# A change to a kernel

A Trainium2 kernel in Tile. Each change is traced through the code before it is run; then its result is given, and at the end why.

## The inputs

From the reference program:

~~~python
D_MODEL = 1024
BATCH = 1
SEQ = 512
DEPTH = 1
DEC_BATCH = 1
DEC_SEQ = 64
PAST_LEN = 512
CHUNK = 64
N_HEADS = 16
KV_HEADS = 4
HEAD_DIM = 64
GROUP = N_HEADS // KV_HEADS
WINDOW = 128
N_WIN_CHUNKS = WINDOW // CHUNK
BAND = WINDOW + CHUNK
CONV_W = 31
D_CONV = D_MODEL
D_FF = ((8 * D_MODEL // 3 + 255) // 256) * 256
NUM_BUCKETS = 32
MAX_DISTANCE = 128
EPS = 1e-6
NEG = -1e30
Q_W = N_HEADS * HEAD_DIM
KV_W = KV_HEADS * HEAD_DIM
IN_W = Q_W + 2 * KV_W + 2 * D_CONV + 2 * D_MODEL
kernel_name = "chunk_causal_hybrid_swa_conformer_step"
_drawn_inputs = setup_inputs
def setup_inputs(seed: int = 0) -> dict:
    key = jax.random.key(seed)
    ks = jax.random.split(key, 32)
    f32 = jnp.float32
    nrm = lambda k, s, sc: jax.random.normal(k, s, f32) * sc
    return {
        "x_prompt": nrm(ks[0], (BATCH, SEQ, D_MODEL), 1.0),
        "x_sample": nrm(ks[1], (DEC_BATCH, DEC_SEQ, D_MODEL), 1.0),
        "cache_k": nrm(ks[2], (DEPTH, DEC_BATCH, WINDOW, KV_HEADS, HEAD_DIM), 1.0),
        "cache_v": nrm(ks[3], (DEPTH, DEC_BATCH, WINDOW, KV_HEADS, HEAD_DIM), 1.0),
        "cache_conv": nrm(ks[4], (DEPTH, DEC_BATCH, CONV_W - 1, D_CONV), 0.5),
        "c_prompt": nrm(ks[5], (BATCH, D_MODEL), 1.0),
        "c_sample": nrm(ks[6], (DEC_BATCH, D_MODEL), 1.0),
        "rel_table": nrm(ks[7], (NUM_BUCKETS, N_HEADS), 0.5),
        "w_ada": nrm(ks[8], (DEPTH, D_MODEL, 6 * D_MODEL), 0.5 * D_MODEL ** -0.5),
        "b_ada": nrm(ks[9], (DEPTH, 6 * D_MODEL), 0.01),
        "norm1_g": 1.0 + nrm(ks[10], (DEPTH, D_MODEL), 0.02),
        "norm2_g": 1.0 + nrm(ks[11], (DEPTH, D_MODEL), 0.02),
        "w_in": nrm(ks[12], (DEPTH, D_MODEL, IN_W), D_MODEL ** -0.5),
        "sink": nrm(ks[13], (DEPTH, N_HEADS), 0.5),
        "w_attn_out": nrm(ks[14], (DEPTH, Q_W, D_MODEL), Q_W ** -0.5),
        "dw_w": nrm(ks[15], (DEPTH, CONV_W, D_CONV), CONV_W ** -0.5),
        "dw_b": nrm(ks[16], (DEPTH, D_CONV), 0.01),
        "conv_ln_g": 1.0 + nrm(ks[17], (DEPTH, D_CONV), 0.02),
        "conv_ln_b": nrm(ks[18], (DEPTH, D_CONV), 0.01),
        "w_conv_out": nrm(ks[19], (DEPTH, D_CONV, D_MODEL), D_CONV ** -0.5),
        "w_out": nrm(ks[20], (DEPTH, D_MODEL, D_MODEL), D_MODEL ** -0.5),
        "w_ffn_up": nrm(ks[21], (DEPTH, D_MODEL, 2 * D_FF), D_MODEL ** -0.5),
        "w_ffn_down": nrm(ks[22], (DEPTH, D_FF, D_MODEL), D_FF ** -0.5),
        "final_g": 1.0 + nrm(ks[23], (D_MODEL,), 0.02),
    }
def setup_inputs(seed=0):
    import zlib
    import numpy as np
    out = dict(_drawn_inputs(seed))
    spreads = {}
    factors = {'rel_table': 5.102,
     'b_ada': 3.868,
     'norm1_g': 2.773,
     'norm2_g': 8.0,
     'sink': 64.0,
     'dw_b': 8.0,
     'conv_ln_g': 23.231,
     'conv_ln_b': 46.683,
     'final_g': 8.078}
    for name, (base, spread) in spreads.items():
        noise = np.random.default_rng([zlib.crc32(name.encode()), seed]).standard_normal(out[name].shape)
        drawn = base * np.exp(spread * noise) if base else spread * noise
        out[name] = __import__('jax').numpy.asarray(drawn.astype(out[name].dtype))
    for name, factor in factors.items():
        out[name] = (out[name] * factor).astype(out[name].dtype)
    return out
~~~

## The kernel

This version passes the check below. Parts that the changes do not touch are left out, as marked.

~~~python
import math
from contextlib import ExitStack, contextmanager
import numpy as np
import concourse.bass as bass
import concourse.tile as tile
from concourse import mybir
from concourse._compat import with_exitstack
from concourse.masks import make_identity
F32 = mybir.dt.float32
BF16 = mybir.dt.bfloat16
F32R = mybir.dt.float32r
AF = mybir.ActivationFunctionType
ALU = mybir.AluOpType
PSUM = bass.MemoryType.PSUM
DRAM = bass.MemoryType.DRAM
P = 128
D = 1024
KT = D // P
NS = 64
NP = 512
NT = NS + NP
CA = 320
CB = NT - CA
HALF = ((0, CA), (CA, NT))
SEG = (((0, NS, 1), (NS, CA, 0)), ((CA, NT, 0),))
NCH = NT // 64
DFF = 2816
FT = DFF // P
CW = 31
HIST = CW - 1
ZW = HIST + NS + HIST + NP
YW = NT + HIST
EPS = 1e-6
WINDOW = 128
BAND = WINDOW + 64
NB_KEYS = WINDOW + NT
NBLK = NB_KEYS // 64
V_N1, V_N2, V_NF, V_LG, V_LB, V_DB, V_BA, V_DW, V_SK, V_CT = 0, 8, 16, 24, 32, 40, 48, 96, 344, 352
V_W = 368
SH1, SC1, GT1, SH2, SC2, GT2 = 0, 8, 16, 24, 32, 40
N_EARLY = 4
SIDE = 5
LOADS = (0, -1, 1, 2, 3, -2, 4, 5, 6, 7)
ROW_SH = (0,)
COL_SH = tuple(k for k in range(KT) if k not in ROW_SH)
ENG = mybir.EngineType
TAPS = [2, 1, 1]
N_GLU = [("g", i) if s == 0 else ("a", i) for i in range(8) for s in range(2)]
N_P0 = [("v", 0), ("k", 0)] + [("q", i) for i in range(4)]
N_P1 = [("v", 1), ("k", 1)] + [("q", 4 + i) for i in range(4)]
N_GA = [("ga", i) for i in range(8)]
N_GB = [("gb", i) for i in range(8)]
N_IN = N_GLU + N_P0 + N_P1 + N_GB[:N_EARLY] + N_GA + N_GB[N_EARLY:]
@with_exitstack
def layer_kernel(ctx: ExitStack, tc: tile.TileContext, a):
    nc = tc.nc
    cp = ctx.enter_context(tc.tile_pool(name="cp", bufs=1))
    ps = ctx.enter_context(tc.tile_pool(name="ps", bufs=1, space=PSUM))
    dr = ctx.enter_context(tc.tile_pool(name="dr", bufs=1, space=DRAM))
    def sb(shape, tag, dt=F32, bufs=1):
        return cp.tile(shape, dt, tag=tag, name=tag, bufs=bufs)
    def bank(tag):
        return ps.tile([P, 512], F32, tag=tag, name=tag)
    def bank2(tag):
        return ps.tile([P, 2, 512], F32, tag=tag, name=tag)
# ... lines 66 to 70 left out
    for g in range(2):
        t = sb([P, D], f"kv{2 + g}")
        (nc.vector if g else nc.gpsimd).memset(t, 0.0)
        nc.sync.dma_start(out=t[0:1], in_=a["crow"][:, D * g : D * g + D])
        crow.append(t)
    ident = sb([P, P], "ident")
    make_identity(nc, ident)
# ... lines 78 to 86 left out
    nc.vector.memset(epsc, EPS)
    def rstd_rows(out, sqs, n, mk, whole=True):
        c = {CA: 80, CB: 128}[n]
        m = n // c
        st = out[:c, 504 : 504 + m]
        rs = sb([P, 4], "rs", bufs=2)[:c, :m]
        dgs = []
        def zero():
            nc.tensor.matmul(st, lhsT=one1[:, :c], rhs=zc[0:1].to_broadcast([1, m]), start=True, stop=False)
        def add(sq, last):
            for j in range(m):
                nc.tensor.matmul(
                    st[:, j : j + 1], lhsT=sq[:, j * c : j * c + c], rhs=ones[:, 0:1], start=False, stop=last and j == m - 1
                )
        def root():
            nc.scalar.activation(out=rs, in_=st, func=AF.Sqrt, bias=epsc[:c])
            nc.vector.reciprocal(out=rs, in_=rs)
            dg = mk()[:c, :n].rearrange("p (j x) -> p j x", x=c)
            dgs.append(dg)
            for j in range(m):
                if j % 2:
                    nc.scalar.activation(out=dg[:, j], in_=ident[:c, :c], func=AF.Copy, scale=rs[:, j : j + 1])
                else:
                    nc.vector.tensor_scalar(out=dg[:, j], in0=ident[:c, :c], scalar1=rs[:, j : j + 1], scalar2=None, op0=ALU.mult)
        def spread():
            for j in range(m):
                nc.tensor.matmul(out[:, j * c : j * c + c], lhsT=one[:c], rhs=dgs[0][:, j], start=True, stop=True)
            return out[:, :n]
# ... lines 115 to 117 left out
        for i, sq in enumerate(sqs):
# ... lines 119 to 121 left out
    def shift_split(x, o, hi, lo, f, h):
        for s0, s1, g in SEG[h]:
            xs = x[:, s0 - o : s1 - o]
            nc.scalar.activation(out=hi[:, s0:s1], in_=xs, func=AF.Identity, bias=ada[:, f, g : g + 1])
            nc.vector.scalar_tensor_tensor(
                out=lo[:, s0:s1], in0=xs, scalar=ada[:, f, g : g + 1], in1=hi[:, s0:s1].bitcast(F32),
                op0=ALU.add, op1=ALU.subtract,
            )
    def vcol(o, i):
        return vec[:, o + i : o + i + 1]
# ... lines 132 to 141 left out
    DCH = ((0, 8), (8, 16), (16, 22))
# ... lines 143 to 146 left out
    for i, (key, _, nk) in enumerate(chunks):
# ... lines 148 to 153 left out
    RAW, SPL = 3, 4
    hold = {}
    def load_raw():
        i = state["raw"]
        key, src, nk = chunks[i]
        t = sb([P, KT, P], "wraw", bufs=RAW)
        nc.sync.dma_start(out=t[:, :nk], in_=src)
        raws[i] = t
        state["raw"] = i + 1
    def split_unit():
        i, key, k0, n = units[state["unit"]]
# ... lines 165 to 173 left out
        nc.scalar.copy(out=hi, in_=src)
        nc.gpsimd.tensor_sub(out=lo, in0=src, in1=hi.bitcast(F32))
        split[key, k0] = (hi, lo)
        state["unit"] += 1
    def weights(key, ahead=2):
        while state["unit"] <= min(len(units) - 1, last_unit[key] + ahead):
            split_unit()
        while state["raw"] < min(len(chunks), units[last_unit[key]][0] + 1 + RAW):
            load_raw()
        def w(k, whole=False):
            hi, lo = split[key, k // 4 * 4]
            return hi.rearrange("p k n -> p (k n)") if whole else (hi[:, k % 4], lo[:, k % 4])
        return w
    def mm3(out, w, k, xh, xl, first, last):
        hi, lo = w(k)
        nc.tensor.matmul(out, lhsT=hi, rhs=xh, start=first, stop=False)
        nc.tensor.matmul(out, lhsT=hi, rhs=xl, start=False, stop=False)
        nc.tensor.matmul(out, lhsT=lo, rhs=xh, start=False, stop=last)
    mmtags = {"l": ["m0", "m1"], "i": 0}
    def mmbank():
        l = mmtags["l"]
        mmtags["i"] += 1
        return bank(l[mmtags["i"] % len(l)])
    def gemm(key, xs, halves=(0, 1)):
        out = []
        for h in halves:
            w = weights(key, 1 + h)
            b = mmbank()
            n = HALF[h][1] - HALF[h][0]
            for k in range(KT):
                xh, xl = xs(k, h)
                mm3(b[:, :n], w, k, xh, xl, k == 0, k == KT - 1)
            out.append(b[:, :n])
        return out
    with tc.tile_pool(name="sp", bufs=1) as sp:
        def st(shape, tag, dt=F32, bufs=1):
            return sp.tile(shape, dt, tag=tag, name=tag, bufs=bufs)
# ... lines 211 to 224 left out
        def load_first(k0):
            for i in range(SIDE):
                nc.sync.dma_start(out=raws[i][:, k0 : k0 + 4], in_=a["w_in"][i][:, k0 : k0 + 4])
        def in_pair(tags):
            return tuple(sb([P, 4, P], t, F32R) for t in tags)
        def in_kv(j):
            t = sb([P, 2, 4, P], f"kv{j}", F32R)
            return t[:, 0], t[:, 1]
# ... lines 233 to 251 left out
        FULL = ((0, NS, 1), (NS, NT, 0))
        cdram = dr.tile([2, D], F32, tag="cdram", name="cdram")
# ... lines 254 to 260 left out
        ssum = sb([P, NT], "gbr0")
        rstd = sb([P, NT], "gbr2")
        def ada_cols(out, wt, cbt, dumps, gs=(0, 1)):
            for g in gs:
                nc.vector.scalar_tensor_tensor(
                    out=dumps[g], in0=wt, scalar=1.0, in1=cbt[:, g], op0=ALU.mult, op1=ALU.mult,
                    accum_out=out[:, g : g + 1],
                )
        def scales(which, src, bias, norm, k0, k1):
            for k in range(k0, k1):
                nc.vector.scalar_tensor_tensor(
                    out=sc_a[:, which, k], in0=src[:, k], scalar=bias[:, k : k + 1],
                    in1=vcol(norm, k).to_broadcast([P, 2]), op0=ALU.add, op1=ALU.mult,
                )
        def ada_col(k, i0, i1):
            if k in ROW_SH:
                return
            for i in range(i0, i1):
                nc.tensor.matmul(
                    cols[:, 2 * k : 2 * k + 2], lhsT=wat[k][1][:, i], rhs=ct[:, i], start=i == 0, stop=i == KT - 1
                )
        def make_t(k):
            for s0, s1, g in FULL:
                nc.vector.scalar_tensor_tensor(
                    out=xt[k][:, s0:s1], in0=xt[k][:, s0:s1], scalar=sc_a[:, 0, k, g : g + 1],
                    in1=rstd[:, s0:s1], op0=ALU.mult, op1=ALU.mult,
                )
        def shift(k):
            f = SH1 + k
            src = cols[:, 2 * k : 2 * k + 2]
            if k in ROW_SH:
                src = ada[:, f]
                ada_cols(src, wat[k][1], cb, dumps)
            nc.vector.tensor_scalar_add(out=ada[:, f], in0=src, scalar1=vcol(V_BA, f))
        def make_h(k):
            f = SH1 + k
            make_t(k)
            for s0, s1, g in FULL:
                nc.scalar.activation(
                    out=hh[k][:, s0:s1], in_=xt[k][:, s0:s1], func=AF.Identity, bias=ada[:, f, g : g + 1]
                )
            for s0, s1, g in FULL:
                nc.vector.scalar_tensor_tensor(
                    out=hl[k][:, s0:s1], in0=xt[k][:, s0:s1], scalar=ada[:, f, g : g + 1],
                    in1=hh[k][:, s0:s1].bitcast(F32), op0=ALU.add, op1=ALU.subtract,
                )
# ... lines 307 to 319 left out
        with tc.manual_schedule(engines={ENG.PE, ENG.DVE, ENG.Activation, ENG.Pool}):
            nc.scalar.activation(out=ct, in_=vec[:, V_CT : V_CT + 16].rearrange("p (k g) -> p k g", g=2), func=AF.Silu)
            nc.vector.tensor_scalar_add(out=bsc, in0=vec[:, V_BA + SC1 : V_BA + SC1 + 8], scalar1=1.0)
            def broadcast(g):
                t = bank2("cva" if g else "sa")
                for j in range(2):
                    nc.tensor.matmul(
                        t[:, j], lhsT=one, rhs=crow[g][:, 512 * j : 512 * j + 512], start=True, stop=True
                    )
                nc.scalar.activation(out=cb[:, g], in_=t.rearrange("p a b -> p (a b)"), func=AF.Silu)
# ... lines 330 to 350 left out
            def keep_up(n):
                for _ in range(n):
                    nc.tensor.matmul(idle, lhsT=zr.to_broadcast([P, P]), rhs=zr.to_broadcast([P, 512]), start=True, stop=True)
            keep_up(6)
            parts_ = [rstd_rows(outs[h], None, c1 - c0, lambda h=h: sb([P, CA], f"gbr{1 - h}" if h else "lsum"), False) for h, (c0, c1) in enumerate(HALF)]
# ... lines 356 to 363 left out
            for h, (c0, c1) in enumerate(HALF):
                nc.scalar.copy(out=rstd[:, c0:c1], in_=parts_[h][2]())
                split_unit()
                if h == 0:
# ... lines 368 to 374 left out
            keep_up(6)
            cva = bank2("cva")
            acc_a = [bank("m0"), bank("m1"), bank("s2"), cva[:, 0], cva[:, 1]]
            acc_b = [tails[:, j // 2, CB * (j % 2) : CB * (j % 2) + CB] for j in range(4)]
            accs = [[acc_a[t][:, :CA], acc_b[t] if t < len(acc_b) else None] for t in range(SIDE)]
            for k in range(KT):
                n = k + 1
                if n < KT:
# ... lines 383 to 385 left out
                    make_h(n)
                between = [(lambda i=i: ada_col(k + 2, i, i + 1)) for i in range(KT)] if k + 2 < KT else []
                for i in range(3):
                    kpass(k, i)
                for _ in range({1: 3, 2: 2}.get(k, 0)):
                    split_unit()
        nc.sync.dma_start(out=cdram.rearrange("g d -> (g d)").unsqueeze(0), in_=cb[0:1].rearrange("p g d -> p (g d)"))
    def hx(k, h):
        c0, c1 = HALF[h]
        return hh[k][:, c0:c1], hl[k][:, c0:c1]
    zt = [sb([P, ZW], f"z{i}") for i in range(8)]
    cc = sb([P, 8, HIST], "gbr1")
    nc.sync.dma_start(out=cc, in_=a["ccT"])
    for i in range(8):
        nc.gpsimd.tensor_copy(out=zt[i][:, 0:HIST], in_=cc[:, i])
        nc.gpsimd.memset(zt[i][:, HIST + NS : 2 * HIST + NS], 0.0)
    ncv = sb([P, 8, 2, HIST], "ncv")
    mid = ctx.enter_context(ExitStack())
    ap_ = mid.enter_context(tc.tile_pool(name="ap", bufs=1))
    def at(shape, tag, dt=F32, bufs=1):
        return ap_.tile(shape, dt, tag=tag, name=tag, bufs=bufs)
    Z_P = 2 * HIST + NS
    sgs = {}
    def evac_g(h, b):
        c0, c1 = HALF[h]
        if h == 0:
            sgs[0] = at([P, NT], "sv")
        nc.scalar.activation(out=sgs[0][:, c0:c1], in_=b, func=AF.Sigmoid)
    def evac_a(i, h, b):
        z, s = zt[i], sgs[0]
        if h == 0:
            nc.vector.tensor_mul(out=z[:, HIST : HIST + NS], in0=b[:, :NS], in1=s[:, :NS])
            nc.vector.tensor_mul(out=z[:, Z_P : Z_P + CA - NS], in0=b[:, NS:CA], in1=s[:, NS:CA])
            nc.gpsimd.tensor_copy(out=ncv[:, i, 1], in_=z[:, NS : NS + HIST])
        else:
            nc.vector.tensor_mul(out=z[:, Z_P + CA - NS : ZW], in0=b, in1=s[:, CA:NT])
            nc.gpsimd.tensor_copy(out=ncv[:, i, 0], in_=z[:, ZW - HIST : ZW])
            if i:
                pending.append(i)
    pending, active = [], []
    cvtags = {"l": ["cva", "sa"]}
    def run_bg(n):
        for _ in range(n):
            while pending and len(active) < len(cvtags["l"]):
                used = [c[2] for c in active]
                tag = [t for t in cvtags["l"] if t not in used]
                if not tag:
                    break
                active.append([pending.pop(0), 0, tag[0]])
            if not active:
                return
            c = active.pop(0)
            conv_tap(*c)
            c[1] += 1
            if c[1] < CW:
                active.append(c)
    cvt = {}
    done = []
    def conv_done(i, acc):
        nc.scalar.copy(out=zt[i][:, 0:NS], in_=acc[:, 0:NS])
        nc.scalar.copy(out=zt[i][:, NS:NT], in_=acc[:, NS + HIST : YW])
        done.append(i)
        if len(done) == 2:
            ln["sum"] = sb([P, NT], "lsum")
            nc.gpsimd.tensor_add(out=ln["sum"], in0=zt[done[0]][:, :NT], in1=zt[i][:, :NT])
        elif len(done) > 2:
            nc.gpsimd.tensor_add(out=ln["sum"], in0=ln["sum"], in1=zt[i][:, :NT])
    ln = {}
    def conv_tap(i, j, tag):
        if j == 0:
            cvt[i] = bank2(tag)
        acc = cvt[i].rearrange("p a b -> p (a b)")[:, :YW]
        src = zt[i][:, j : j + YW]
        w = vcol(V_DW, i * CW + j)
        if j == 0:
            nc.vector.tensor_scalar(out=acc, in0=src, scalar1=w, scalar2=vcol(V_DB, i), op0=ALU.mult, op1=ALU.add)
        else:
            nc.vector.scalar_tensor_tensor(out=acc, in0=src, scalar=w, in1=acc, op0=ALU.mult, op1=ALU.add)
        if j == CW - 1:
            conv_done(i, acc)
    pbg = []
    def run_pbg(n):
        for _ in range(min(n, len(pbg))):
            pbg.pop(0)()
    def pool_tap(i, j):
        src = zt[i][:, j : j + YW]
        w = vcol(V_DW, i * CW + j)
        if j == 0:
            cvt[i] = sb([P, YW], "gbr0")
            nc.scalar.activation(out=cvt[i], in_=src, func=AF.Identity, scale=w, bias=vcol(V_DB, i))
            return
        t = at([P, YW], ("ph", "pl")[j % 2])
        nc.scalar.activation(out=t, in_=src, func=AF.Copy, scale=w)
        nc.gpsimd.tensor_add(out=cvt[i], in0=cvt[i], in1=t)
        if j == CW - 1:
            conv_done(i, cvt[i])
# ... lines 482 to 485 left out
    rb = bank("s2")
    nc.tensor.matmul(rb[0:16, 0:256], lhsT=tab, rhs=oneh, start=True, stop=True)
    rbs = at([16, 255], "bias1", bufs=2)
    nc.scalar.mul(rbs, rb[0:16, 0:255], -1.0)
    rbd = dr.tile([16, 64 * 255], F32, tag="rbd", name="rbd")
    nc.sync.dma_start(
        out=rbd.rearrange("h (q r) -> h q r", r=255),
        in_=rbs.unsqueeze(1).to_broadcast([16, 64, 255]),
    )
    pbg.extend([(lambda t=t: pool_tap(0, t)) for t in range(CW)])
    for t in range(SIDE):
        for h in range(2):
            if accs[t][h] is None:
                continue
            if t % 2:
                evac_a(t // 2, h, accs[t][h])
            else:
                evac_g(h, accs[t][h])
    def proj(kind, i, halves=(0, 1)):
        for h in halves:
            b = gemm(("in", N_IN.index((kind, i))), hx, (h,))[0]
            if kind == "g":
                evac_g(h, b)
            elif kind == "a":
                evac_a(i, h, b)
            elif kind == "k":
                evac_k(i, h, b)
            elif kind == "v":
                evac_v(i, h, b)
            elif kind == "q":
                evac_q(i, h, b)
            else:
                j = i // 2 if kind == "ga" else gbs(i)
                if h == 0 and i % 2 == 0 and (kind == "ga" or i >= N_EARLY):
                    sigs[j] = sb([P, 2, NT], f"kv{j}")
                c0, c1 = HALF[h]
                o = sigs[j][:, i % 2, c0:c1] if j in sigs else None
                if kind == "gb" and i < N_EARLY:
                    if h == 0:
                        gbr[i] = sb([P, YW], f"gbr{i}") if i < 3 else at([P, NT], "sv")
                    nc.scalar.copy(out=gbr[i][:, c0:c1], in_=b)
                elif kind == "ga":
                    nc.scalar.copy(out=o, in_=b)
                else:
                    nc.scalar.activation(out=o, in_=b, func=AF.Sigmoid)
    sigs, gbr = {}, {}
    def gbs(i):
        return 4 + (i // 2 + 2) % 4
    mmtags["l"] = ["m0", "m1", "s2", "s3"]
    proj(*N_GLU[SIDE - 1], (1,))
    for t in N_GLU[SIDE:]:
        proj(*t)
        run_bg(7)
        run_pbg(3)
    ko = sb([P, 2, 192], "ko")
    vo = sb([P, 2, 192], "vo")
    ckv = sb([P, 2, 2, P], "ckv")
    nc.sync.dma_start(out=ckv, in_=a["ckv"])
    nc.sync.dma_start(out=a["o_cache"], in_=a["ckv_tail"])
    qh = [sb([P, NCH, 4, 64], f"qa{p}", F32R) for p in range(2)]
    ql = [sb([P, NCH, 4, 64], f"qa{2 + p}", F32R) for p in range(2)]
    kh, kl, vh, vl = ([None, None] for _ in range(4))
    nsink = at([P, 8], "nsink")
    nc.vector.tensor_scalar_mul(nsink, vec[:, V_SK : V_SK + 8], -1.0)
    def load_bias(p):
        out = []
        for u in range(2):
            t = at([P, 2, BAND], f"bias{u}", bufs=2)
            for i in range(2):
                for s in range(2):
                    hd = (2 * p + s) * 4 + 2 * u + i
                    src = rbd[hd, 63 : 63 + 254 * 64].rearrange("(q r) -> q r", r=254)[:, :BAND]
                    nc.sync.dma_start(out=t[64 * i : 64 * i + 64, s], in_=src)
            out.append(t)
        return out
    def kv_store(p):
        kh[p] = sb([P, 2, NB_KEYS], f"kv{4 * p}", F32R)
        kl[p] = sb([P, 2, NB_KEYS], f"kv{4 * p + 1}", F32R)
        vh[p] = sb([P, NBLK, P], f"kv{4 * p + 2}", F32R)
        vl[p] = sb([P, NBLK, P], f"kv{4 * p + 3}", F32R)
        for t in (kh[p], kl[p]):
            nc.gpsimd.memset(t[0:64, 1].bitcast(F32), 0.0)
            nc.gpsimd.memset(t[64:128, 0].bitcast(F32), 0.0)
        for t in (vh[p], vl[p]):
            nc.gpsimd.memset(t[0:64, :, 64:128].bitcast(F32), 0.0)
            nc.gpsimd.memset(t[64:128, :, 0:64].bitcast(F32), 0.0)
        put_k(p, ckv[:, 0, p], 0)
        put_v(p, ckv[:, 1, p].rearrange("p (j d) -> p j d", d=64), 0, 2, compact=True)
    def put_k(p, src, c0):
        n = src.shape[-1]
        for s in range(2):
            r = slice(64 * s, 64 * s + 64)
            dst = kh[p][r, s, c0 : c0 + n]
            nc.scalar.copy(out=dst, in_=src[r])
            nc.vector.tensor_sub(out=kl[p][r, s, c0 : c0 + n], in0=src[r], in1=dst.bitcast(F32))
    def put_v(p, src, b0, n, compact=False):
        for s in range(2):
            r = slice(64 * s, 64 * s + 64)
            x = src[r] if compact else src[r, :, 64 * s : 64 * s + 64]
            dst = vh[p][r, b0 : b0 + n, 64 * s : 64 * s + 64]
            nc.scalar.copy(out=dst, in_=x)
            nc.vector.tensor_sub(out=vl[p][r, b0 : b0 + n, 64 * s : 64 * s + 64], in0=x, in1=dst.bitcast(F32))
    def evac_kv_out(t, p, h, b):
        if h == 0:
            nc.scalar.copy(out=t[:, p, 0:64], in_=b[:, 0:64])
        else:
            nc.scalar.copy(out=t[:, p, 64:192], in_=b[:, CB - 128 : CB])
    def evac_k(p, h, b):
        put_k(p, b, WINDOW + HALF[h][0])
        evac_kv_out(ko, p, h, b)
    vds = {}
    def evac_v(p, h, b):
        if h == 0:
            vds[0] = at([P, NCH, 2, 64], "sv")
        vd = vds[0]
        c0, c1 = HALF[h][0] // 64, HALF[h][1] // 64
        nc.scalar.copy(
            out=vd[:, c0:c1],
            in_=b.rearrange("p (c t) -> p c t", t=64).unsqueeze(2).to_broadcast([P, c1 - c0, 2, 64]),
        )
        evac_kv_out(vo, p, h, b)
        for c in range(c0, c1, 4):
            late.append(lambda c=c, n=min(4, c1 - c): turn_v(p, vd, c, n))
    late = []
    def turn_v(p, vd, c, n):
        t = bank("s3")
        for x in range(n):
            nc.tensor.transpose(t[:, x * P : (x + 1) * P], vd[:, c + x].rearrange("p a b -> p (a b)"), ident)
        put_v(p, t[:, : n * P].rearrange("p (c x) -> p c x", x=P), 2 + c, n)
    def evac_q(j, h, b):
        p, i = j // 4, j % 4
        c0, c1 = HALF[h]
        src = b.rearrange("p (c t) -> p c t", t=64)
        dh = qh[p][:, c0 // 64 : c1 // 64, i]
        nc.scalar.activation(out=dh, in_=src, func=AF.Copy, scale=-0.125)
        nc.vector.scalar_tensor_tensor(
            out=ql[p][:, c0 // 64 : c1 // 64, i], in0=src, scalar=-0.125, in1=dh.bitcast(F32),
            op0=ALU.mult, op1=ALU.subtract,
        )
    def chunk_range(ch):
        b0 = 0 if ch == 0 else max(3, ch)
        j0 = 0 if ch <= 0 else max(0, 3 - ch)
        return b0, j0
    biases, sps, probs, pts = {}, {}, {}, {}
    def scores(p, ch, u):
        b0, j0 = chunk_range(ch)
        n = (3 - j0) * 64
        o = j0 * 64
        s = bank("s2")
        sv = s[:, : 2 * n].rearrange("p (s k) -> p s k", s=2)
        k0 = b0 * 64
        lh = qh[p][:, ch, 2 * u : 2 * u + 2].rearrange("p a b -> p (a b)")
        ll = ql[p][:, ch, 2 * u : 2 * u + 2].rearrange("p a b -> p (a b)")
        nc.tensor.matmul(sv, lhsT=lh, rhs=kh[p][:, :, k0 : k0 + n], start=True, stop=False)
        nc.tensor.matmul(sv, lhsT=ll, rhs=kh[p][:, :, k0 : k0 + n], start=False, stop=False)
        nc.tensor.matmul(sv, lhsT=lh, rhs=kl[p][:, :, k0 : k0 + n], start=False, stop=True)
        nm = at([P, 2], "nm", bufs=4)
        den = at([P, 2], "den", bufs=4)
        e = at([P, 2, BAND + 1], f"e{u}")
        nc.vector.tensor_copy(out=e[:, :, BAND], in_=nsink[:, 4 * p + 2 * u : 4 * p + 2 * u + 2])
        for x in range(2):
            c = 4 * p + 2 * u + x
            nc.vector.tensor_tensor_reduce(
                out=e[:, x, o:BAND], in0=sv[:, x], in1=biases[p][u][:, x, o:BAND], scale=1.0,
                scalar=nsink[:, c : c + 1], op0=ALU.add, op1=ALU.min, accum_out=nm[:, x : x + 1],
            )
            nc.scalar.activation(
                out=e[:, x, o:], in_=e[:, x, o:], func=AF.Exp, scale=-1.0,
                bias=nm[:, x : x + 1], accum_out=den[:, x : x + 1],
            )
        probs[u] = (e, den)
    def normalise(p, ch, u):
        _, j0 = chunk_range(ch)
        e, den = probs[u]
        pn = at([P, 3, 2, 64], "pn", bufs=2)
        nc.vector.reciprocal(out=den, in_=den)
        for x in range(2):
            nc.gpsimd.tensor_scalar(
                out=pn[:, j0:3, x], in0=e[:, x, j0 * 64 : BAND].rearrange("p (j t) -> p j t", t=64),
                scalar1=den[:, x : x + 1], scalar2=0.0, op0=ALU.mult, op1=ALU.add,
            )
        probs[u] = pn
    def transposes(p, ch, u):
        _, j0 = chunk_range(ch)
        if u == 0:
            pts[0] = bank2("sa").rearrange("p a b -> p (a b)")[:, : 3 * 256].rearrange("p (j u x) -> p j u x", u=2, x=P)
        for j in range(j0, 3):
            nc.tensor.transpose(pts[0][:, j, u], probs[u][:, j].rearrange("p a b -> p (a b)"), ident)
    def parts(ch):
        _, j0 = chunk_range(ch)
        pt = pts[0]
        ph = at([P, 3, 2, P], "ph", F32R)
        pl = at([P, 3, 2, P], "pl", F32R)
        nc.scalar.copy(out=ph[:, j0:3], in_=pt[:, j0:3])
        nc.vector.tensor_sub(out=pl[:, j0:3], in0=pt[:, j0:3], in1=ph[:, j0:3].bitcast(F32))
        return ph, pl
    def values(p, ch, ph, pl):
        b0, j0 = chunk_range(ch)
        o = bank("s3")[:, :256]
        for j in range(j0, 3):
            blk = b0 + j - j0
            hi = ph[:, j].rearrange("p u x -> p (u x)")
            lo = pl[:, j].rearrange("p u x -> p (u x)")
            nc.tensor.matmul(o, lhsT=vh[p][:, blk], rhs=hi, start=j == j0, stop=False)
            nc.tensor.matmul(o, lhsT=vh[p][:, blk], rhs=lo, start=False, stop=False)
            nc.tensor.matmul(o, lhsT=vl[p][:, blk], rhs=hi, start=False, stop=j == 2)
        src = o.rearrange("p (i t) -> p i t", t=64)
        nc.scalar.copy(out=qh[p][:, ch], in_=src)
        nc.vector.tensor_sub(out=ql[p][:, ch], in0=src, in1=qh[p][:, ch].bitcast(F32))
    kv_store(0)
    kv_store(1)
    mmtags["l"] = ["m0", "m1", "s2"]
    for t in N_P0:
        proj(*t)
        if late and t[0] != "v":
            late.pop(0)()
        run_bg(6)
        run_pbg(2)
    mmtags["l"] = ["m0", "m1"]
    cvtags["l"] = ["cva"]
    while any(c[2] == "sa" for c in active):
        run_bg(1)
    run_pbg(len(pbg))
    fill = [(kind, i, (h,)) for kind, i in N_P1 + N_GB[:N_EARLY] + N_GA for h in range(2)]
    for p in range(2):
        biases[p] = load_bias(p)
    steps = [(p, ch, u) for p in range(2) for ch in range(NCH) for u in range(2)]
    rest = [j for j, st_ in enumerate(steps) if st_[2]]
    free = len(steps) - len(fill)
    gaps = [rest[(2 * j + 1) * len(rest) // (2 * free)] for j in range(free)]
    pv = {}
    with tc.manual_schedule(engines={ENG.PE, ENG.DVE, ENG.Activation, ENG.Pool}):
        for j, (p, ch, u) in enumerate(steps):
            last = steps[j - 1] if j else None
            job = fill.pop(0) if j not in gaps else None
            if job:
                weights(("in", N_IN.index(job[:2])), 1 + job[2][0])
            scores(p, ch, u)
            run_bg(TAPS[0])
            normalise(p, ch, u)
            if job:
                proj(*job)
            run_bg(TAPS[1 + u])
            if late and j > 1 and u == 0:
                late.pop(0)()
            if last:
                transposes(*last)
                if last[2]:
                    pv[0] = last[:2] + parts(last[1])
            if u == 1 and j > 1:
                values(*pv.pop(0))
        proj("gb", N_EARLY, (0,))
        transposes(*steps[-1])
        pv[0] = steps[-1][:2] + parts(steps[-1][1])
        proj("gb", N_EARLY, (1,))
        values(*pv.pop(0))
    for i in range(N_EARLY):
        j = gbs(i)
        if i % 2 == 0:
            sigs[j] = sb([P, 2, NT], f"kv{j}")
        nc.scalar.activation(out=sigs[j][:, i % 2], in_=gbr[i][:, :NT], func=AF.Sigmoid)
    nc.sync.dma_start(out=a["o_k"], in_=ko)
    nc.sync.dma_start(out=a["o_v"], in_=vo)
    nc.sync.dma_start(out=a["o_conv"], in_=ncv)
    run_pbg(len(pbg))
    mid.close()
    with tc.tile_pool(name="lp", bufs=1) as lp:
        def lt(shape, tag, dt=F32, bufs=1):
            return lp.tile(shape, dt, tag=tag, name=tag, bufs=bufs)
        cb2 = lt([P, 2, D], "cb2")
        nc.sync.dma_start(out=cb2.rearrange("p g d -> p (g d)"),
                            in_=cdram.rearrange("g d -> (g d)").partition_broadcast(P))
        dump2 = lt([P, D], "dump2", BF16)
        ada_todo = []
        for j, f in enumerate([GT1 + k for k in range(8)] + [SH2 + k for k in range(8)] + [SC2 + k for k in range(8)] + [GT2 + k for k in range(8)]):
            ada_todo.append((KT + len(ROW_SH) + j, f))
        def ada_bg():
            j, f = ada_todo.pop(0)
            t = lt([P, D], "wat2", bufs=2)
            nc.sync.dma_start(out=t, in_=a["w_ada_n"][j])
            ada_cols(ada[:, f], t, cb2, [dump2, dump2])
            nc.vector.tensor_scalar_add(out=ada[:, f], in0=ada[:, f], scalar1=vcol(V_BA, f))
        mmtags["l"] = ["m0", "m1", "s2", "s3"]
        def ln_mean():
            mu = bank2("sa")
            for h, (c0, c1) in enumerate(HALF):
                nc.tensor.matmul(mu[:, h, : c1 - c0], lhsT=ones, rhs=ln["sum"][:, c0:c1], start=True, stop=True)
            ln["mu"] = mu
        def ln_center(i):
            for h, (c0, c1) in enumerate(HALF):
                nc.vector.tensor_sub(out=zt[i][:, c0:c1], in0=zt[i][:, c0:c1], in1=ln["mu"][:, h, : c1 - c0])
            q = lt([P, NT], "ltmp", bufs=2) if 0 < i < 7 else sb([P, NT], "lsum" if i == 0 else "gbr0")
            nc.scalar.activation(out=q, in_=zt[i][:, :NT], func=AF.Square)
            if i % 7 == 0:
                ln.setdefault("sq", []).append(q)
            else:
                nc.gpsimd.tensor_add(out=ln["sq"][0], in0=ln["sq"][0], in1=q)
        def ln_rstd():
            var = bank2("cva")
            ln["r"] = [
                rstd_rows(var[:, h], [t[:, c0:c1] for t in ln["sq"]], c1 - c0, lambda: lt([P, NT], "ltmp", bufs=2))
                for h, (c0, c1) in enumerate(HALF)
            ]
        ch_, cl_ = [None] * 8, [None] * 8
        def ln_out(i):
            ch_[i], cl_[i] = sb([P, NT], f"h{i}", F32R), sb([P, NT], f"h{8 + i}", F32R)
            z = zt[i][:, :NT]
            for h, (c0, c1) in enumerate(HALF):
                nc.vector.tensor_mul(out=z[:, c0:c1], in0=z[:, c0:c1], in1=ln["r"][h])
            g = lt([P, NT], "ltmp", bufs=2)
            nc.scalar.activation(out=g, in_=z, func=AF.Sigmoid, scale=vcol(V_LG, i), bias=vcol(V_LB, i))
            nc.vector.tensor_scalar(out=z, in0=z, scalar1=vcol(V_LG, i), scalar2=vcol(V_LB, i), op0=ALU.mult, op1=ALU.add)
            nc.vector.tensor_mul(out=g, in0=g, in1=z)
            nc.scalar.copy(out=ch_[i], in_=g)
            nc.vector.tensor_sub(out=cl_[i], in0=g, in1=ch_[i].bitcast(F32))
        def att(k, h):
            p, i = k // 4, k % 4
            c0, c1 = HALF[h]
            return qh[p][:, c0 // 64 : c1 // 64, i], ql[p][:, c0 // 64 : c1 // 64, i]
        while pending or active:
            run_bg(1)
        ln_mean()
        for n in range(N_EARLY + 1, 8):
            proj("gb", n)
        for n in range(8):
            ln_center(n)
        ln_rstd()
        for n in range(8):
            b = gemm(("ao", n), att)
            g = sigs[n // 2][:, n % 2]
            nc.scalar.activation(out=g, in_=g, func=AF.Sigmoid)
            for h, (c0, c1) in enumerate(HALF):
                nc.vector.tensor_mul(out=g[:, c0:c1], in0=b[h], in1=g[:, c0:c1])
            ln_out(n)
        for _ in range(8):
            ada_bg()
        def cx(k, h):
            c0, c1 = HALF[h]
            return ch_[k][:, c0:c1], cl_[k][:, c0:c1]
        mq = [sb([P, 4, NT], f"qa{i}", F32R) for i in range(4)]
        mh = [mq[k // 4][:, k % 4] for k in range(8)]
        ml = [mq[2 + k // 4][:, k % 4] for k in range(8)]
        def in_kv(j, part):
            if part == 0:
                kvw[j] = [sb([P, 2, 4, P], f"kv{2 * j + x}", F32R) for x in range(2)]
            return kvw[j][0][:, part], kvw[j][1][:, part]
        kvw = {}
        for j in range(4):
            for part in range(2):
                hold[("wo", 2 + j), 4 * part] = lambda j=j, part=part: in_kv(j, part)
        for n in range(8):
            b = gemm(("co", n), cx)
            ya = sigs[n // 2][:, n % 2]
            g = sigs[gbs(n)][:, n % 2]
            for h, (c0, c1) in enumerate(HALF):
                nc.vector.tensor_mul(out=g[:, c0:c1], in0=b[h], in1=g[:, c0:c1])
                m = lt([P, CA], "ltmp", bufs=2)
                nc.vector.tensor_add(out=m[:, : c1 - c0], in0=ya[:, c0:c1], in1=g[:, c0:c1])
                nc.scalar.copy(out=mh[n][:, c0:c1], in_=m[:, : c1 - c0])
                nc.vector.tensor_sub(out=ml[n][:, c0:c1], in0=m[:, : c1 - c0], in1=mh[n][:, c0:c1].bitcast(F32))
            for _ in range(3):
                ada_bg()
        scales(1, ada[:, SC2 : SC2 + 8], one[:, 0:8], V_N2, 0, 8)
    fp = ctx.enter_context(tc.tile_pool(name="fp", bufs=1))
    def ft(shape, tag, dt=F32, bufs=1):
        if tag.startswith("gbr"):
            return sb(shape, tag, dt)
        return fp.tile(shape, dt, tag=tag, name=tag, bufs=bufs)
    xtags = [f"fx{16 + j}" for j in range(4)] + ["gbr0", "gbr1", "gbr2", "f21"]
    for j in range(2):
        for part in range(2):
            tg = xtags[4 * j + 2 * part : 4 * j + 2 * part + 2]
            hold[("wo", 6 + j), 4 * part] = lambda tg=tg: tuple(ft([P, 4, P], t, F32R) for t in tg)
    x1 = []
    for k in range(8):
        t = sb([P, NT], f"z{k}")
        nc.sync.dma_start(out=t, in_=a["xT"][:, k])
        x1.append(t)
    def mx(k, h):
        c0, c1 = HALF[h]
        return mh[k][:, c0:c1], ml[k][:, c0:c1]
    def residual(n, h, b, kind, ssq, base=None):
        c0, c1 = HALF[h]
        for s0, s1, g in SEG[h]:
            nc.vector.scalar_tensor_tensor(
                out=x1[n][:, s0:s1], in0=b[:, s0 - c0 : s1 - c0], scalar=ada[:, kind + n, g : g + 1],
                in1=x1[n][:, s0:s1], op0=ALU.mult, op1=ALU.add,
            )
        q = sb([P, CA], ("ko", "vo")[h]) if n == 0 else ft([P, CA], "sq", bufs=3)
        nc.scalar.activation(out=q[:, : c1 - c0], in_=x1[n][:, c0:c1], func=AF.Square)
        if n % 7 == 0:
            ssq.append(q)
        else:
            nc.gpsimd.tensor_add(out=ssq[0][:, : c1 - c0], in0=ssq[0][:, : c1 - c0], in1=q[:, : c1 - c0])
    def half_rstd(h, ssq, tag):
        n = HALF[h][1] - HALF[h][0]
        return rstd_rows(bank(tag), [t[:, :n] for t in ssq], n, lambda: sb([P, CA], "lsum"))
    h2 = [sb([P, NT], f"h{i}", F32R) for i in range(16)]
    def make_h2(k, h, r):
        c0, c1 = HALF[h]
        x = ft([P, CA], "xh", bufs=2)
        for s0, s1, g in SEG[h]:
            nc.vector.scalar_tensor_tensor(
                out=x[:, s0 - c0 : s1 - c0], in0=x1[k][:, s0:s1], scalar=sc_a[:, 1, k, g : g + 1],
                in1=r[:, s0 - c0 : s1 - c0], op0=ALU.mult, op1=ALU.mult,
            )
        shift_split(x, c0, h2[k], h2[8 + k], SH2 + k, h)
# ... lines 893 to 902 left out
    def h2x(k, h):
        c0, c1 = HALF[h]
        return h2[k][:, c0:c1], h2[8 + k][:, c0:c1]
    fparts = []
    kvf = {}
    def halves(t):
        return [t[:, :CA], t[:, CA:NT]]
    for i in range(FT):
# ... lines 911 to 920 left out
        elif i < 20:
            t = ft([P, 2, CA], f"fx{i}", F32R)
            fparts.append([[t[:, x], kvf[2 * (i - 16) + x][:, 2 * NT :]] for x in range(2)])
        else:
            fparts.append([halves(ft([P, NT], t, F32R)) for t in xtags[2 * i - 36 : 2 * i - 34]])
    for i in range(FT):
        sil = []
        for h, b in enumerate(gemm(("fg", i), h2x)):
            n = HALF[h][1] - HALF[h][0]
            s = ft([P, CA], "tmp", bufs=3)[:, :n]
            nc.scalar.activation(out=s, in_=b, func=AF.Silu)
            sil.append(s)
        for h, b in enumerate(gemm(("fu", i), h2x)):
            s = sil[h]
            nc.vector.tensor_mul(out=s, in0=b, in1=s)
            nc.scalar.copy(out=fparts[i][0][h], in_=s)
            nc.vector.tensor_sub(out=fparts[i][1][h], in0=s, in1=fparts[i][0][h].bitcast(F32))
    def in_h(j):
        return tuple(sb([P, 4, P], f"h{2 * j + x}", F32R) for x in range(2))
    dn = [(u[1], u[2], u[3]) for u in units if u[1][0] == "fd" and u[1][1] > 0]
    for j, (key, k0, n) in enumerate(dn):
        hold[key, k0] = lambda j=j % 8, n=n: tuple(t[:, :n] for t in in_h(j))
    ssqs = [[], []]
    def down(n, h, ws, k0=0, k1=FT):
        for k in range(k0, k1):
            j = k // 8
            c0, c1 = HALF[h]
            mm3(accs[h][:, : c1 - c0], ws[j], k - 8 * j, fparts[k][0][h], fparts[k][1][h], k == 0, k == FT - 1)
# ... lines 949 to 951 left out
        for h, (c0, c1) in enumerate(HALF):
# ... lines 953 to 955 left out
    accs = [mmbank(), mmbank()]
    rst = [rstd_rows(bank(("cva", "sa")[h]), None, c1 - c0, lambda: ft([P, CA], "xh", bufs=2), False)
           for h, (c0, c1) in enumerate(HALF)]
    def stats(h, i):
        n = HALF[h][1] - HALF[h][0]
        rst[h][0](ssqs[h][i][:, :n], i == 1)
    with tc.manual_schedule(engines={ENG.PE, ENG.DVE, ENG.Activation, ENG.Pool}):
        nc.scalar.activation(out=sb([P, 4], "rs", bufs=2)[:, 0:1], in_=ssqs[0][0][:, 0:1], func=AF.Sqrt)
        down(7, 0, ws)
        residual(7, 0, accs[0][:, :CA], GT2, ssqs[0])
        stats(0, 0)
        down(7, 1, ws, 0, 4)
# ... lines 968 to 970 left out
        down(7, 1, ws, 4, 9)
        r = rst[0][2]()
        for k in range(8):
            nc.vector.scalar_tensor_tensor(
                out=x1[k][:, :CA], in0=x1[k][:, :CA], scalar=vcol(V_NF, k), in1=r, op0=ALU.mult, op1=ALU.mult,
            )
            nc.sync.dma_start(out=a["o_y"][:, k, :CA], in_=x1[k][:, :CA])
        for k in range(5, 7):
            nc.scalar.activation(out=x1[k][:, CA:], in_=x1[k][:, CA:], func=AF.Copy, scale=vcol(V_NF, k))
        down(7, 1, ws, 9, FT)
        residual(7, 1, accs[1][:, :CB], GT2, ssqs[1])
        stats(1, 1)
        rst[1][1]()
        r = rst[1][2]()
        y = sb([P, 8, CB], "qa1")
        rc = ft([P, CA], "xh", bufs=2)[:, :CB]
        nc.scalar.copy(out=rc, in_=r)
        for k in range(5, 7):
            nc.gpsimd.tensor_mul(out=y[:, k], in0=x1[k][:, CA:], in1=rc)
        for k in (0, 1, 2, 3, 4, 7):
            nc.vector.scalar_tensor_tensor(
                out=y[:, k], in0=x1[k][:, CA:], scalar=vcol(V_NF, k), in1=r, op0=ALU.mult, op1=ALU.mult,
            )
            for k0, k1 in {0: [(0, 1)], 2: [(1, 3), (5, 7)], 4: [(3, 5)], 7: [(7, 8)]}.get(k, []):
                nc.sync.dma_start(out=a["o_y"][:, k0:k1, CA:], in_=y[:, k0:k1])
def rel_buckets():
    rel = np.arange(256, dtype=np.int64) - (WINDOW + 63)
    nb, max_exact = 16, 8
    n = np.abs(rel)
    nf = np.maximum(n, 1).astype(np.float32)
    large = max_exact + (
        np.log(nf / np.float32(max_exact)) / np.float32(math.log(128 / max_exact)) * np.float32(nb - max_exact)
    ).astype(np.int32)
    large = np.minimum(large, nb - 1)
    return np.where(rel > 0, nb, 0) + np.where(n < max_exact, n, large)
def kernel(**inputs):
    import concourse.bacc as bacc
    from concourse.bass_utils import run_bass_kernel_spmd
    x = {k: np.asarray(v) for k, v in inputs.items()}
    cat = np.concatenate
    cont = np.ascontiguousarray
    def tiles(w):
        k, n = w.shape
        return cont(w.reshape(k // P, P, n // P, P).transpose(2, 1, 0, 3))
    def cols(v):
        return v.reshape(-1, P).T
# ... lines 1017 to 1022 left out
    order = []
    for kind, i in N_IN:
        order.append(qcols[P * i : P * i + P] if kind == "q" else start[kind] + P * i + np.arange(P))
    w_in_t = tiles(w_in[:, cat(order)])
    w_up = x["w_ffn_up"][0]
# ... lines 1028 to 1054 left out
    ckv_tail = cat([ck[64:].reshape(64, 256), cv[64:].reshape(64, 256)], axis=1)
    onehot = (rel_buckets()[None, :] == np.arange(32)[:, None]).astype(np.float32)
    arrays = {
        "vec": vec, "crow": c.reshape(1, 2 * D), "xT": xT, "w_ada_k": w_ada_k, "w_ada_n": w_ada_n,
# ... lines 1059 to 1070 left out
    for k, v in arrays.items():
        aps[k] = nc.dram_tensor(k, v.shape, mybir.dt.from_np(v.dtype), kind="ExternalInput").ap()
    for k, s in outs.items():
        aps[k] = nc.dram_tensor(k, s, F32, kind="ExternalOutput").ap()
# ... lines 1075 to 1079 left out
    tail = np.asarray(r["o_cache"])
    def kv(o, old):
        t = np.asarray(o).transpose(2, 1, 0).reshape(192, 4, 64)
        new_s = cat([old.reshape(64, 4, 64), t[:64]], axis=0)
        return cont(t[64:])[None, None], new_s[None, None]
# ... lines 1085 to 1091 left out
~~~

## The check

Each version is built for the chip and then run in the instruction-level simulator with its race detector on. The run must end, and the outputs must be finite and agree with the reference within bounds. A version can fail by a data race, a semaphore race, a deadlock, NaN or inf, wrong values, a read of memory that it has not written, or a refusal by the build. The simulator fills memory that was never written with NaN and refuses most reads of bytes that still belong to an earlier tile. Tile gives a tile its slot at its first write; tiles of one tag take their slots in the order in which the code first writes them, while other ready work may be reordered; a deadlock over slots is found when the kernel is built.

## Change 1, to the kernel above

~~~diff
--- before.py
+++ after.py
@@ -44,7 +44,8 @@
 ROW_SH = (0,)
 COL_SH = tuple(k for k in range(KT) if k not in ROW_SH)
 ENG = mybir.EngineType
-TAPS = [2, 1, 1]
+TAPS = (2, 1, 1)
+EARLY = 8
 N_GLU = [("g", i) if s == 0 else ("a", i) for i in range(8) for s in range(2)]
 N_P0 = [("v", 0), ("k", 0)] + [("q", i) for i in range(4)]
 N_P1 = [("v", 1), ("k", 1)] + [("q", 4 + i) for i in range(4)]
@@ -424,8 +425,8 @@
                 pending.append(i)
     pending, active = [], []
     cvtags = {"l": ["cva", "sa"]}
-    def run_bg(n):
-        for _ in range(n):
+    def run_bg(n, first=None):
+        for x in range(n):
             while pending and len(active) < len(cvtags["l"]):
                 used = [c[2] for c in active]
                 tag = [t for t in cvtags["l"] if t not in used]
@@ -434,6 +435,8 @@
                 active.append([pending.pop(0), 0, tag[0]])
             if not active:
                 return
+            if first and x % 3 < 2:
+                active.sort(key=lambda c: c[2] != first)
             c = active.pop(0)
             conv_tap(*c)
             c[1] += 1
@@ -503,7 +506,10 @@
                 evac_g(h, accs[t][h])
     def proj(kind, i, halves=(0, 1)):
         for h in halves:
-            b = gemm(("in", N_IN.index((kind, i))), hx, (h,))[0]
+            products(kind, i, h)()
+    def products(kind, i, h):
+        b = gemm(("in", N_IN.index((kind, i))), hx, (h,))[0]
+        def out():
             if kind == "g":
                 evac_g(h, b)
             elif kind == "a":
@@ -528,6 +534,7 @@
                     nc.scalar.copy(out=o, in_=b)
                 else:
                     nc.scalar.activation(out=o, in_=b, func=AF.Sigmoid)
+        return out
     sigs, gbr = {}, {}
     def gbs(i):
         return 4 + (i // 2 + 2) % 4
@@ -605,13 +612,14 @@
         )
         evac_kv_out(vo, p, h, b)
         for c in range(c0, c1, 4):
-            late.append(lambda c=c, n=min(4, c1 - c): turn_v(p, vd, c, n))
+            late.append(lambda wait=False, c=c, n=min(4, c1 - c): turn_v(p, vd, c, n, wait))
     late = []
-    def turn_v(p, vd, c, n):
+    def turn_v(p, vd, c, n, wait):
         t = bank("s3")
         for x in range(n):
             nc.tensor.transpose(t[:, x * P : (x + 1) * P], vd[:, c + x].rearrange("p a b -> p (a b)"), ident)
-        put_v(p, t[:, : n * P].rearrange("p (c x) -> p c x", x=P), 2 + c, n)
+        put = lambda: put_v(p, t[:, : n * P].rearrange("p (c x) -> p c x", x=P), 2 + c, n)
+        return put if wait else put()
     def evac_q(j, h, b):
         p, i = j // 4, j % 4
         c0, c1 = HALF[h]
@@ -695,14 +703,14 @@
     kv_store(0)
     kv_store(1)
     mmtags["l"] = ["m0", "m1", "s2"]
+    cvtags["l"] = ["cva"]
     for t in N_P0:
         proj(*t)
         if late and t[0] != "v":
             late.pop(0)()
-        run_bg(6)
+        run_bg(6, "sa")
         run_pbg(2)
     mmtags["l"] = ["m0", "m1"]
-    cvtags["l"] = ["cva"]
     while any(c[2] == "sa" for c in active):
         run_bg(1)
     run_pbg(len(pbg))
@@ -721,29 +729,34 @@
             if job:
                 weights(("in", N_IN.index(job[:2])), 1 + job[2][0])
             scores(p, ch, u)
-            run_bg(TAPS[0])
+            run_bg(TAPS[0] - (j < EARLY))
             normalise(p, ch, u)
-            if job:
-                proj(*job)
+            out = products(*job[:2], *job[2]) if job else None
             run_bg(TAPS[1 + u])
-            if late and j > 1 and u == 0:
-                late.pop(0)()
+            turned = late.pop(0)(True) if late and j > 1 and u == 0 else None
             if last:
                 transposes(*last)
                 if last[2]:
                     pv[0] = last[:2] + parts(last[1])
             if u == 1 and j > 1:
                 values(*pv.pop(0))
+            if turned:
+                turned()
+            if out:
+                out()
         proj("gb", N_EARLY, (0,))
         transposes(*steps[-1])
         pv[0] = steps[-1][:2] + parts(steps[-1][1])
         proj("gb", N_EARLY, (1,))
         values(*pv.pop(0))
-    for i in range(N_EARLY):
-        j = gbs(i)
-        if i % 2 == 0:
-            sigs[j] = sb([P, 2, NT], f"kv{j}")
-        nc.scalar.activation(out=sigs[j][:, i % 2], in_=gbr[i][:, :NT], func=AF.Sigmoid)
+        for i in range(N_EARLY):
+            j = gbs(i)
+            if i % 2 == 0:
+                sigs[j] = sb([P, 2, NT], f"kv{j}")
+            nc.scalar.activation(out=sigs[j][:, i % 2], in_=gbr[i][:, :NT], func=AF.Sigmoid)
+        for i in range(8):
+            g = sigs[i // 2][:, i % 2]
+            nc.scalar.activation(out=g, in_=g, func=AF.Sigmoid)
     nc.sync.dma_start(out=a["o_k"], in_=ko)
     nc.sync.dma_start(out=a["o_v"], in_=vo)
     nc.sync.dma_start(out=a["o_conv"], in_=ncv)
@@ -774,12 +787,13 @@
         def ln_center(i):
             for h, (c0, c1) in enumerate(HALF):
                 nc.vector.tensor_sub(out=zt[i][:, c0:c1], in0=zt[i][:, c0:c1], in1=ln["mu"][:, h, : c1 - c0])
-            q = lt([P, NT], "ltmp", bufs=2) if 0 < i < 7 else sb([P, NT], "lsum" if i == 0 else "gbr0")
+            tag = {0: "lsum", 4: "gbr1", 5: "gbr2", 7: "gbr0"}.get(i)
+            q = sb([P, NT], tag) if tag else lt([P, NT], "ltmp", bufs=2)
             nc.scalar.activation(out=q, in_=zt[i][:, :NT], func=AF.Square)
-            if i % 7 == 0:
+            if i in (0, 4, 7):
                 ln.setdefault("sq", []).append(q)
             else:
-                nc.gpsimd.tensor_add(out=ln["sq"][0], in0=ln["sq"][0], in1=q)
+                (nc.gpsimd if i > 4 else nc.vector).tensor_add(out=ln["sq"][-1], in0=ln["sq"][-1], in1=q)
         def ln_rstd():
             var = bank2("cva")
             ln["r"] = [
@@ -813,7 +827,6 @@
         for n in range(8):
             b = gemm(("ao", n), att)
             g = sigs[n // 2][:, n % 2]
-            nc.scalar.activation(out=g, in_=g, func=AF.Sigmoid)
             for h, (c0, c1) in enumerate(HALF):
                 nc.vector.tensor_mul(out=g[:, c0:c1], in0=b[h], in1=g[:, c0:c1])
             ln_out(n)
@@ -983,14 +996,15 @@
         rst[1][1]()
         r = rst[1][2]()
         y = sb([P, 8, CB], "qa1")
-        rc = ft([P, CA], "xh", bufs=2)[:, :CB]
-        nc.scalar.copy(out=rc, in_=r)
-        for k in range(5, 7):
-            nc.gpsimd.tensor_mul(out=y[:, k], in0=x1[k][:, CA:], in1=rc)
         for k in (0, 1, 2, 3, 4, 7):
             nc.vector.scalar_tensor_tensor(
                 out=y[:, k], in0=x1[k][:, CA:], scalar=vcol(V_NF, k), in1=r, op0=ALU.mult, op1=ALU.mult,
             )
+            if k == 0:
+                rc = ft([P, CA], "xh", bufs=2)[:, :CB]
+                nc.scalar.copy(out=rc, in_=r)
+                for k in range(5, 7):
+                    nc.gpsimd.tensor_mul(out=y[:, k], in0=x1[k][:, CA:], in1=rc)
             for k0, k1 in {0: [(0, 1)], 2: [(1, 3), (5, 7)], 4: [(3, 5)], 7: [(7, 8)]}.get(k, []):
                 nc.sync.dma_start(out=a["o_y"][:, k0:k1, CA:], in_=y[:, k0:k1])
 def rel_buckets():
~~~

### Trace

1. Hunks in order.
- `TAPS` becomes a tuple and `EARLY = 8` is new.
- `run_bg(n, first=None)` may sort `active` by PSUM tag (`cva`, `sa`).
- `proj` is split into `products`, which issues the gemm, and a returned `out`, which evacuates.
- `late` entries take `wait`; `turn_v` (tag `s3`) may return its `put_v` as a closure.
- `cvtags["l"] = ["cva"]` moves before the `N_P0` loop, which now calls `run_bg(6, "sa")`.
- The attention loop issues one tap fewer for `j < 8`, and defers `turned()` and `out()` to the end of the step.
- The sigmoids of `gbr` and of the `ga` tiles move into the manual schedule; the one in the `ao` loop is removed.
- `ln_center` makes three partial sums, with `gbr1` and `gbr2` as new homes and some adds on the Vector engine.
- In the tail, `rc` and the Pool products move inside the `for k` loop, under `if k == 0`.

2. `run_bg`. Suppose `active` holds one `cva` and one `sa` convolution when the `N_P0` loop starts. With `["cva"]` the refill test is `len(active) < 1`, so nothing starts while either is active. Calls x=0,1 take `sa`, x=2 takes the head of the unsorted list, x=3,4 take `sa`, x=5 the head. Can a convolution start on a tag in use? Refill needs an empty list, and then takes `cva`. Can `sa` survive into attention? `while any(c[2] == "sa" for c in active)` drains it before `pts[0] = bank2("sa")`. Repeated taps on one `acc` are read-after-write on one engine, where the Trainium skill warns that the pipeline drain alone is not enough; both taps name the same tile, so Tile's tracking supplies the wait.

3. `products`/`out`. `job` is `(kind, i, (h,))`, so `products(*job[:2], *job[2])` binds kind, i, h. `b`, `kind`, `i` and `h` are captured per call. Bank turnover: job j uses one of `m0`/`m1`, job j+2 the same tag. The evacuation of job j is issued at the end of step j, two steps ahead of the next writer. PE at step j+2 therefore waits on ACT/DVE work issued earlier. Could those ACT/DVE instructions wait on later PE work? Before them in step j come `scores`, `parts` and `values`, and the PE work that these read (matmuls, and for `parts` the `transposes`) precedes in PE order. No cycle appears.

4. `split_unit` inside `weights` at step j+1: its ACT copy waits for the slot of units used by products of step j or earlier, already in the PE stream. Part of `split_unit` is left out; the printed copy and subtract show nothing that reverses this.

5. The fill count: 6 + 4 + 8 = 18 jobs, two halves, 36; `steps` is 2·9·2 = 36; `free` is 0 and `gaps` is empty. Jobs 0–11 are `N_P1`, 12–19 `gb`, 20–35 `ga`. Step 0's `out` adds two `late` entries (c=0, 4), step 1's adds one (c=5). Pops occur at j=2, 4, 6, all after the appends, although the append now comes later within its step.

6. `turned`. It is made only when `u == 0`; `values`, the other `s3` user here, runs only when `u == 1`. Thus `put_v` is issued before the next `s3` writer. In the `N_P0` loop `late.pop(0)()` has `wait=False`, so `return put if wait else put()` runs it at once. `vh[1]` is complete at j=6, and its first read is for p=1, after j=18. `vd` in `sv` is last read at j=6; `gbr[3]` takes `sv` at j=18.

7. Deferred evacuations against readers. `q` jobs of p=1 end at j=11; `scores(1, …)` starts at j=18. `ga0` takes `kv0` at j=20, after `values` for p=0's last chunk at j=19. The delay within a step changes none of these.

8. The moved sigmoids. `gbs(0)=6`, `gbs(2)=7`: `kv6`/`kv7` held `vh[1]`/`vl[1]`, last read by `values(*pv.pop(0))` just before. `sigs[0..3]` were all made by jobs 20–35. `gbr[3]` in pool `ap` is read before `mid.close()`. Is any tile passed through the sigmoid twice? The `ao` line is removed, so each `ga` tile gets exactly one.

9. `ln_center`. i=0 goes to `lsum`, list of one; i=1..3 add to it on DVE; i=4 appends `gbr1`; i=5 (`gbr2`) and i=6 (`ltmp`) add to `sq[-1]`, the `gbr1` tile, on Pool; i=7 appends `gbr0`. Every square is counted once, in three tiles. `gbr1`/`gbr2` last held `gbr[1]`/`gbr[2]`, read in step 8's sigmoids. `NT` = 576 columns is less than `YW`. All operands of the Pool adds are in SBUF. `rstd_rows` receives three entries through `for i, sq in enumerate(sqs)`; the body that sets the last flag is left out, so that point stays open.

10. The tail. `r` lies in PSUM; `rc` is copied by ACT, and Pool reads only SBUF: `y`, `x1`, `rc`. Legal. Now the loop by hand.
- First trip: k=0. DVE writes `y[:, 0]`. `if k == 0` holds; `rc` is copied; then `for k in range(5, 7)` runs with the same Python name, k=5 and k=6. After it, k is 6.
- Next line: `{0: [(0, 1)], 2: …, 4: …, 7: …}.get(k, [])` evaluates `.get(6, [])`, the empty list. No DMA is issued on this trip.
- Second trip: k=1, no key. Third: k=2 issues (1,3) and (5,7). k=3 none. k=4 issues (3,5). k=7 issues (7,8).

11. Is `o_y[:, 0:1, CA:]` written anywhere else? The first-half stores write `a["o_y"][:, k, :CA]`, columns 0–319 only. The printed second-half stores cover k=1..7. The pair (0, 1) was reachable only at key 0, which is now never looked up. Columns 320–575 of slab 0, 128 × 256 values, stay unwritten although `y[:, 0]` was computed. The lines after this loop go straight to `rel_buckets`, so no later store fills the hole. Does the Pool work itself suffer? No: k=5, 6 are the intended indices, and `y[:, 5:7]` is stored at k=2.

12. How it shows. No instruction reads that DRAM region, so no read of unwritten memory is refused on the way. The builder has no cause to refuse a missing store. The output tensor is copied back with the never-written bytes, which the simulator fills with NaN; the finite test on the output would meet them. Were the output buffer zeroed instead, the result would be wrong values, a lesser possibility.

13. Weighing. The dropped store is certain on every schedule and for every input. The reordered evacuations, tag reuse and `run_bg` sorting close on the printed lines; only the left-out end of `rstd_rows` is open. The forecast is that the run ends and NaN stands in the last 256 tokens of the first 128 model columns of the output.

Verdict before the run: it produces NaN or inf (chance of passing: 3 in 100).

### Result

The version produced NaN or inf.

~~~text
output 0 (1, 512, 1024): relative error nan (under 2e-2 is asked for); farthest at (0, 256, 0): nan for 3.6667661666870117; 32768 of 524288 elements are not finite
output 1 (1, 64, 1024): relative error 3.747e-06 (under 2e-2 is asked for); farthest at (0, 45, 886): 13.435503005981445 for 13.435790061950684
output 2 (1, 1, 128, 4, 64): relative error 2.360e-06 (under 2e-2 is asked for); farthest at (0, 0, 17, 0, 13): 9.22566032409668 for 9.225726127624512
output 3 (1, 1, 128, 4, 64): relative error 2.392e-06 (under 2e-2 is asked for); farthest at (0, 0, 100, 0, 57): 11.48690128326416 for 11.486974716186523
output 4 (1, 1, 30, 1024): relative error 2.908e-06 (under 2e-2 is asked for); farthest at (0, 0, 2, 668): -7.684963226318359 for -7.685030937194824
output 5 (1, 1, 128, 4, 64): relative error 2.329e-06 (under 2e-2 is asked for); farthest at (0, 0, 119, 3, 57): -8.489368438720703 for -8.489421844482422
output 6 (1, 1, 128, 4, 64): relative error 2.345e-06 (under 2e-2 is asked for); farthest at (0, 0, 119, 3, 42): -10.793147087097168 for -10.793214797973633
output 7 (1, 1, 30, 1024): relative error 2.450e-06 (under 2e-2 is asked for); farthest at (0, 0, 21, 904): 7.458045959472656 for 7.458109378814697
~~~

## Trying a fix

Steps 10 and 11 found this fault. The message's 32768 non-finite elements of output 0 are the 128 × 256 values of slab 0, and its farthest point (0, 256, 0) is prompt token 256, which is column 320 = NS + 256, where `CA:` starts.

~~~diff
--- before.py
+++ after.py
@@ -1004,6 +1004,6 @@
                 rc = ft([P, CA], "xh", bufs=2)[:, :CB]
                 nc.scalar.copy(out=rc, in_=r)
-                for k in range(5, 7):
-                    nc.gpsimd.tensor_mul(out=y[:, k], in0=x1[k][:, CA:], in1=rc)
+                for m in range(5, 7):
+                    nc.gpsimd.tensor_mul(out=y[:, m], in0=x1[m][:, CA:], in1=rc)
             for k0, k1 in {0: [(0, 1)], 2: [(1, 3), (5, 7)], 4: [(3, 5)], 7: [(7, 8)]}.get(k, []):
                 nc.sync.dma_start(out=a["o_y"][:, k0:k1, CA:], in_=y[:, k0:k1])
~~~

With `m` as the inner name, `k` is still 0 at the lookup, so the pair (0, 1) is stored; the pairs then cover all eight slabs once. The Pool products keep indices 5 and 6 and still precede their store at k = 2. No tile or slot is added, only one DMA that the version before the change also issued. The other seven outputs already agree within bounds, and the run ended without a race, so little risk remains. Chance of passing: 97 in 100.

The patched version passed the check.

The run confirms the forecast: with `m` as the inner name, every output agrees and is finite. It does not show a chip, since the patched version was not run on one. The patch cures the fault by issuing the missing store, adds no order and gives up no part of the change. The printed code shows no other loop that needs mending this way.

## Why change 1 failed

The rule is Python's own, read from the code: a `for` loop adds no scope, so a function has one variable per name, and it keeps the last value given to it. Before the change the same inner loop stood ahead of the outer one, which then set `k` afresh. A chip would be harmed too: the store is absent from the program, so those outputs would hold whatever the buffer held before (not run).

The trace in hindsight. The forecast was right. Step 10 decided it, by running the first trip with `k` at 6 after the inner loop; steps 11 and 12 carried it to the missing region and its NaN, and these steps hold. Step 5's `late` entries hold on a recount: with `CA` 320 the first half has 5 chunks, giving c=0 and 4, and the second half runs `range(5, 9, 4)`, giving 5. Step 9 left the body of `rstd_rows` open and step 4 part of `split_unit`, so step 13 was wrong to call only the end of `rstd_rows` open. The near-equal outputs 1 to 7, and the patched version, which keeps the three partial sums and the deferred evacuations, settle both points for this check.

To carry over. When a loop is moved inside another loop, check that its variable is not the outer loop's name where a later line of the outer body still reads that name, such as a lookup that issues stores.
